# A change to a kernel

A Trainium2 kernel in raw Bass. Each change is traced through the code before it is run; then its result is given, and at the end why.

## The inputs

From the reference program:

~~~python
D_MODEL = 1024
BATCH = 1
SEQ = 1024
DEPTH = 1
DEC_BATCH = 8
DEC_SEQ = 4
PAST_LEN = 8192
PAGE_SIZE = 128
D_CONV = D_MODEL // 2
D_POOL = D_MODEL - D_CONV
D_MIX = D_CONV + D_POOL
CONV_WIDTH = 31
CONV_CTX = CONV_WIDTH - 1
CONV_HEADS = 8
POOL_WINDOWS = (2, 4, 8, 16)
N_POOL_GROUPS = len(POOL_WINDOWS)
POOL_GROUP = D_POOL // N_POOL_GROUPS
POOL_CTX = max(POOL_WINDOWS) - 1
N_MEM = 256
X_HEADS = 4
X_HEAD_DIM = D_MODEL // X_HEADS
D_FF = 4 * D_MODEL
LN_EPS = 1e-5
DN_ALPHA = (2.0 * DEPTH) ** 0.25
DN_BETA = (8.0 * DEPTH) ** -0.25
kernel_name = "hybrid_conv_pool_xattn_decoder_step"
_drawn_inputs = setup_inputs
def setup_inputs(seed: int = 0) -> dict:
    key = jax.random.key(seed)
    ks = iter(jax.random.split(key, 40))
    nrm = lambda shape, scale: jax.random.normal(next(ks), shape, jnp.float32) * scale
    d_in = 2 * D_CONV + D_POOL
    return {
        "x_prompt": nrm((BATCH, SEQ, D_MODEL), 1.0),
        "x_sample": nrm((DEC_BATCH, DEC_SEQ, D_MODEL), 1.0),
        "mem_prompt": nrm((BATCH, N_MEM, D_MODEL), 1.0),
        "cache_mem_k": nrm((DEPTH, DEC_BATCH, N_MEM, X_HEADS, X_HEAD_DIM), 1.0),
        "cache_mem_v": nrm((DEPTH, DEC_BATCH, N_MEM, X_HEADS, X_HEAD_DIM), DN_BETA),
        "state_conv": nrm((DEPTH, DEC_BATCH, CONV_CTX, D_CONV), 0.5),
        "state_pool": nrm((DEPTH, DEC_BATCH, POOL_CTX, D_POOL), 1.0),
        "w_in": nrm((DEPTH, D_MODEL, d_in), D_MODEL ** -0.5),
        "b_in": nrm((DEPTH, d_in), 0.02),
        "conv_w": nrm((DEPTH, CONV_WIDTH, D_CONV), CONV_WIDTH ** -0.5),
        "conv_b": nrm((DEPTH, D_CONV), 0.02),
        "gn_g": 1.0 + nrm((DEPTH, D_CONV), 0.02),
        "gn_b": nrm((DEPTH, D_CONV), 0.02),
        "pool_w": nrm((DEPTH, N_POOL_GROUPS, POOL_GROUP, POOL_GROUP), POOL_GROUP ** -0.5),
        "pool_scale": 1.0 + nrm((DEPTH, D_POOL), 0.1),
        "w_out": nrm((DEPTH, D_MIX, D_MODEL), D_MIX ** -0.5 * DN_BETA),
        "ln1_g": 1.0 + nrm((DEPTH, D_MODEL), 0.02),
        "ln1_b": nrm((DEPTH, D_MODEL), 0.02),
        "xq_w": nrm((DEPTH, D_MODEL, D_MODEL), D_MODEL ** -0.5),
        "xk_w": nrm((DEPTH, D_MODEL, D_MODEL), D_MODEL ** -0.5),
        "xv_w": nrm((DEPTH, D_MODEL, D_MODEL), D_MODEL ** -0.5 * DN_BETA),
        "xo_w": nrm((DEPTH, D_MODEL, D_MODEL), D_MODEL ** -0.5 * DN_BETA),
        "ln2_g": 1.0 + nrm((DEPTH, D_MODEL), 0.02),
        "ln2_b": nrm((DEPTH, D_MODEL), 0.02),
        "w1": nrm((DEPTH, D_MODEL, D_FF), D_MODEL ** -0.5),
        "b1": nrm((DEPTH, D_FF), 0.02),
        "w2": nrm((DEPTH, D_FF, D_MODEL), D_FF ** -0.5 * DN_BETA),
        "b2": nrm((DEPTH, D_MODEL), 0.02),
        "ln3_g": 1.0 + nrm((DEPTH, D_MODEL), 0.02),
        "ln3_b": nrm((DEPTH, D_MODEL), 0.02),
    }
def setup_inputs(seed=0):
    import zlib
    import numpy as np
    out = dict(_drawn_inputs(seed))
    spreads = {}
    factors = {'b_in': 2.689,
     'conv_b': 6.293,
     'gn_g': 21.4,
     'gn_b': 22.128,
     'ln1_g': 2.729,
     'ln1_b': 2.741,
     'ln2_g': 2.706,
     'ln2_b': 2.747,
     'b1': 4.62,
     'b2': 18.826,
     'ln3_g': 7.581,
     'ln3_b': 8.015,
     'pool_scale': 3.84}
    for name, (base, spread) in spreads.items():
        noise = np.random.default_rng([zlib.crc32(name.encode()), seed]).standard_normal(out[name].shape)
        drawn = base * np.exp(spread * noise) if base else spread * noise
        out[name] = __import__('jax').numpy.asarray(drawn.astype(out[name].dtype))
    for name, factor in factors.items():
        out[name] = (out[name] * factor).astype(out[name].dtype)
    return out
~~~

## The kernel

This version passes the check below. Parts that the changes do not touch are left out, as marked.

~~~python
from contextlib import ExitStack
import concourse.bass as bass
from concourse import mybir
P = 128
D = 1024
NB = D // P
TP = 1024
SB, ST = 8, 4
TS = SB * ST
T = TP + TS
D_CONV = 512
CB = D_CONV // P
# ... lines 13 to 16 left out
PCTX = 15
NMEM = 256
HEADS = 4
FF = 4096
# ... lines 21 to 30 left out
SLAB = NB * P
# ... lines 32 to 34 left out
DPEXT = ST + PCTX
BLK = 2 * T
S_IN, S_K, S_V, S_E1, S_E2, S_XQ, S_XO, S_FF = 0, 12, 20, 28, 32, 36, 44, 54
# ... lines 38 to 40 left out
NSLAB = S_FF + FFG * 2 * GB
GROWS = 3 * 2 * CB
# ... lines 43 to 49 left out
NPAR = _at
NCONST = 3 * P
# ... lines 52 to 57 stand in the diff
SCORE, TURNED, VALUES, DSCORE, DTURNED, DPICK = (6, 7, 0), (1, 4), (2, 5), 3, 5, 2
BY_CHUNK = {2: 0}
UP = FF // P
S_ST = S_FF + UP
GROUPS, UNITS = 6, 4
NU = GROUPS * UNITS
LAST = NSLAB - NB
# ... lines 65 to 72 stand in the diff
DEC_SLOT = [1 + n % 2 for n in range(8)] + [(n + 1) % 3 for n in range(8)]
def mapped(banks):
# ... lines 75 to 97 left out
def decoder_step(nc, hidden, xT, memT, slabs, pool_w, params, consts, conv_state, pool_state, dec_kv,
# ... lines 99 to 105 left out
    O_XH = BASE
    O_XL = O_XH + NB * T * 4
    O_Q = O_XL + NB * T * 4
    O_W = O_Q + NB * BLK * 4
    O_KV = O_W + 6 * SLAB * 4
# ... lines 111 to 114 left out
    def at(name, shape, dt, offset):
        return nc.alloc_sbuf_tensor_at(name, shape, dt, offset=offset)
    xh = at("x_high", [P, NB, T], f32r, O_XH)
    xl = at("x_low", [P, NB, T], f32r, O_XL)
    xf = at("x_full", [P, NB, T], f32, O_XL)
    q = at("mix", [P, NB, 2, T], f32r, O_Q)
    qf = at("mix_full", [P, NB, BLK], f32, O_Q)
# ... lines 122 to 148 left out
    sums = at("window_sums", [P, 2, T], f32, O_KV)
    acc = at("ffn_sum", [P, NB, T], f32, O_KV)
    relu = at("relu", [P, 2, T], f32, O_KV + NB * T * 4)
    s3 = at("ln3_scratch", [P, 4, T], f32, O_XH)
    par = at("params", [P, NPAR], f32, O_PAR)
    con = at("consts", [P, NCONST], f32, O_CON)
    out_high = at("w_out_high", [P, 2, SLAB], f32r, O_Q + CB * BLK * 4)
    out_low = at("w_out_low", [P, 2, SLAB], f32r, O_Q + CB * BLK * 4 + 2 * SLAB * 4)
# ... lines 157 to 161 left out
    forms_high = [at(f"form_high{i}", [P, 7, 2, HT], f32r, o) for i, o in enumerate((O_Q, O_XH))]
    forms_low = [at(f"form_low{i}", [P, 7, 2, HT], f32r, o + 14 * HT * 4) for i, o in enumerate((O_Q, O_XH))]
    forms_full = [at(f"form_full{i}", [P, 7, 2, HT], f32, o + 14 * HT * 4) for i, o in enumerate((O_Q, O_XH))]
# ... lines 165 to 171 stand in the diff
    inv128, inv64, ident = con[:, 0:P], con[:, P:2 * P], con[:, 2 * P:3 * P]
    def col(name, i=0, n=1):
# ... lines 174 to 176 left out
    ps = [banks[:, b, :] for b in range(8)]
    conv_sum = banks[:, 6:8, :].rearrange("p b n -> p (b n)")
    sems = {}
    def sem(name):
        if name not in sems:
            sems[name] = ctx.enter_context(nc.semaphore(name))
        return sems[name]
    full = [sem(f"bank_full{b}") for b in range(8)]
    free = [sem(f"bank_free{b}") for b in range(8)]
    split_done, used = sem("split_done"), sem("slab_used")
    class Own:
        def __init__(self, eng, name):
            self.eng, self.sem, self.n = eng, sem(name), 0
        def done(self, ins):
            ins.then_inc(self.sem, 1)
            self.n += 1
            return self.n
        def wait(self, n=None):
            self.eng.wait_ge(self.sem, self.n if n is None else n)
        def link(self, ins):
            self.done(ins)
            self.wait()
# ... lines 199 to 209 left out
    def slab_arrived(eng, stage, n, p, c, i, last=2):
        b = 3 * p + c
        if c == last:
# ... lines 213 to 216 left out
    def halves(w, p):
        return w[:, p, :].rearrange("p (a n) -> p a n", a=2)
# ... lines 219 to 231 stand in the diff
    def by_banks(ap):
        return ap.rearrange("p (b n) -> p b n", b=2)
    def form_order(i, G):
        by_dve = i in BY_DVE_FORMS
        order = BY_DVE_FORMS if by_dve else BY_POOL_FORMS
        return sem("form_low_dve" if by_dve else "form_low_pool"), len(order) * G + order.index(i) + 1
    ctx.enter_context(nc.allow_non_contiguous_dma(reason="the state's rows are short"))
    block = ctx.enter_context(nc.Block())
    @block.sync
    def _(sp):
        def load(n, p):
            sp.dma_start(raw[:, p, :], slabs[bass.ds(n, 1)].rearrange("a p n -> p (a n)")).then_inc(sem(f"raw_in{p}"), 16)
# ... lines 244 to 285 left out
        def load_next(n):
            sp.wait_ge(split_done, n - 1)
# ... lines 288 to 293 left out
        sp.wait_ge(full[VALUES[1]], FILLED["ATT"][VALUES[1]] + 8)
        load_dec(10, 0)
        for i in range(4):
            load_next(S_XO + 4 + i)
            load_dec(11 + i, 9 + i)
# ... lines 299 to 306 stand in the diff
                for p in range(2):
                    sp.wait_ge(sem(f"hidden_out{p}"), 32)
            elif G == 1:
                sp.wait_ge(used, S_ST)
                sp.wait_ge(sem("acc_set"), NB)
                for p in range(2):
                    sp.wait_ge(sem(f"hidden_out{p}"), 64)
            else:
                sp.wait_ge(sem("st_done"), 7 * UNITS * (G - 1))
            k = 4 * G
# ... lines 317 to 323 stand in the diff
                load_next(S_FF + 4 + j)
            hidden_out(j)
            if j == 9:
                forms_in(0)
        for U in range(NU):
            sp.wait_ge(sem("w_form_low"), 7 * U + 6)
            sp.wait_ge(sem("weight_sums"), 4 * (U + 1))
            load(S_ST + U + 2, U % 2)
            if U % UNITS == 0 and U // UNITS + 1 < GROUPS:
                forms_in(U // UNITS + 1)
            if U == NU - UNITS:
# ... lines 335 to 341 stand in the diff
            load(LAST + j, j % 2)
        for c, (a, z) in enumerate(CHUNKS[:2]):
            for h in range(2):
                sp.wait_ge(sem("x_norm"), NB * (6 + c) + 4 * (h + 1))
                f = slice(4 * h, 4 * h + 4)
                sp.dma_start(yT[:, f, a:z], acc[:, f, a:z]).then_inc(sem("y_out"), 16)
        a, z = CHUNKS[2]
        for k in range(4):
            f = slice(2 * k, 2 * k + 2)
            by_act, by_dve = (sum(j < 2 * k + 2 for j in done) for done in (BY_ACT, BY_DVE))
            sp.wait_ge(sem("y_by_act"), by_act)
            if by_dve:
                sp.wait_ge(sem("y_by_dve"), by_dve)
# ... lines 355 to 363 left out
    def _(pool):
        high_done = sem("high_done")
        own = Own(pool, "pool_own")
# ... lines 367 to 369 left out
        def split(n, p, turn, own=0, slots=(wh, wl), freed=None, at=None):
# ... lines 371 to 379 left out
        def splits(lo, hi):
            with pool.Fori(lo // 2, hi // 2) as i:
                for p in range(2):
                    split(2 * i + p, p, i, MEM_SLABS if lo >= S_E1 else 0)
# ... lines 384 to 526 left out
        pool.tensor_tensor(vl[:], vf[:], vh[:].bitcast(f32), ALU.subtract).then_inc(sem("kv_low"), 1)
# ... lines 528 to 530 left out
        pool.memset(inv64, 1.0 / D).then_inc(sem("inv_d_set"), 1)
        pool.tensor_scalar(minus128[:], inv128, -1.0, None, ALU.mult).then_inc(sem("minus_set"), 1)
        def out_split_low(n):
# ... lines 534 to 536 left out
            pool.tensor_tensor(low[:, slot, :], raw[:, slot, :], high[:, slot, :].bitcast(f32), ALU.subtract).then_inc(split_done, 1)
        def squares_added(c, lo, hi):
            a, z = CHUNKS[c]
# ... lines 540 to 546 stand in the diff
            for j in range(lo, hi):
                pool.wait_ge(sem("x_norm_high"), NB * (3 * (n - 1) + c) + j + 1)
                pool.tensor_tensor(xl[:, j, a:z], xf[:, j, a:z], xh[:, j, a:z].bitcast(f32), ALU.subtract)\
# ... lines 550 to 557 stand in the diff
        squares_added(2, 3, 5)
        ln_low(1, 0, 4)
        split(37, 1, 18, MEM_SLABS, freed=S_E2 + 2)
        squares_added(2, 5, 7)
        ln_low(1, 1)
        ln_low(1, 2)
        splits(38, 44)
        for c, (a, z) in enumerate(CHUNKS):
# ... lines 566 to 569 left out
            for b in range(2):
                ins = pool.tensor_tensor(xf[:, b, a:z], xh[:, b, a:z].bitcast(f32), xl[:, b, a:z].bitcast(f32), ALU.add)
# ... lines 572 to 612 left out
        split(S_FF + 2, 0, S_FF // 2 + 1, MEM_SLABS, freed=S_XO + 7)
        ln_low(2, 2)
        split(S_FF + 3, 1, S_FF // 2 + 1, MEM_SLABS, freed=S_XO + 8)
        def form_low(G, i):
            f = forms_full[G % 2][:, i]
            pool.wait_ge(sem("form_sums"), 4 * (G + 1))
            pool.wait_ge(sem("form_high"), 7 * G + FORM_HIGHS.index(i) + 1)
            pool.tensor_tensor(forms_low[G % 2][:, i], f, forms_high[G % 2][:, i].bitcast(f32), ALU.subtract)\
                .then_inc(sem("form_low_pool"), 1)
        def w_form_low(U, i):
            f = 7 * U + i
# ... lines 624 to 657 stand in the diff
        split(LATE + 1, 1, LAST // 2, MEM_SLABS, freed=S_ST)
        for j in range(2, NB):
            pool.wait_ge(sem("late_w_high"), j - 1)
# ... lines 661 to 670 stand in the diff
        for j in BY_POOL:
            pool.tensor_tensor(acc[:, j, a:z], acc[:, j, a:z], s3[:, 2, a:z], ALU.subtract).then_inc(sem("tail_centred"), 1)
        pool.wait_ge(sem("tail_rstd"), 1)
        for i, j in enumerate(BY_POOL):
            pool.wait_ge(sem("tail_centred"), i + 1)
            pool.tensor_tensor(acc[:, j, a:z], acc[:, j, a:z], s3[:, 0, a:z], ALU.mult).then_inc(sem("tail_scaled"), 1)
    @block.tensor
    def _(pe):
# ... lines 679 to 685 left out
        def slab_chunk(stage, p, c, i, parts, a, z, ready, signal, slots=(wh, wl)):
            b = 3 * p + c
            take(b, FREED[stage][b] + i)
            for k in range(NB):
# ... lines 690 to 693 left out
                last = product(ps[b][:, 0:z - a], slots[0][:, p, w], slots[1][:, p, w], high, low, k == 0, k == NB - 1)
# ... lines 695 to 728 left out
        with pe.Fori(0, 4) as i:
            for p in range(2):
                pe.wait_ge(sem("split_half"), 2 * i + p + 1)
                take(3 * p, FREED["K"][3 * p] + i)
                for k in range(NB):
# ... lines 734 to 736 left out
                    last = product(ps[3 * p][:, 0:NMEM], wh[:, p, w], wl[:, p, w], mem[:, 0, k], mem[:, 1, k], k == 0, k == 7)
# ... lines 738 to 752 left out
        for i in range(4):
            for p in range(2):
                pe.wait_ge(sem("split_half"), S_V - S_K + 2 * i + p + 1)
                for mt in range(2):
# ... lines 757 to 763 left out
                    for k in range(4):
# ... lines 765 to 767 left out
                        last = product(ps[b][:, o:o + 256], mem[:, 0, 4 * p + k, m], mem[:, 1, 4 * p + k, m],
# ... lines 769 to 773 left out
        def half_chunk(stage, p, turn, k0, m, c, ready=None, slots=(wh, wl), pivoted=False):
# ... lines 775 to 777 left out
            for k in range(4):
# ... lines 779 to 781 left out
                last = product(ps[b][:, 0:z - a], slots[0][:, p, w], slots[1][:, p, w], *q_parts(k0 + k, a, z), k == 0,
                               k == 3 and not pivoted)
            if pivoted:
                pe.wait_ge(sem("first_round"), c + 1)
                last = pe.matmul(ps[b][:, 0:z - a], minus128[:], first_round[:, a:z], start=False, stop=True)
            last.then_inc(used if b == 5 else full[b], 1)
        def half_slab(stage, n, p, turn, k0, blocks=(0, 1), ready=None):
# ... lines 789 to 798 left out
        def gn_variances(i):
# ... lines 800 to 802 left out
            for c, (a, z) in enumerate(CHUNKS):
                row = 2 * (CB * c + i)
                w = col("half", GROWS - 2 - row, GROWS)
                last = pe.matmul(ps[6][0:GROWS, 0:z - a], w, qf[:, i, T + a:T + z], start=(i == 0 and c == 0),
# ... lines 807 to 829 left out
        half_slab("E1D", S_E1 + 3, 1, 0, CB, blocks=(1,))
        def ln_stats(n, c):
            a, z = CHUNKS[c]
            src = s
            last_square = squares[:, NB - 1, a:z] if n == 1 else src[:, 3, a:z]
            pe.wait_ge(sem("inv_d_set"), 1)
            late = n == 2 and c == 2
# ... lines 837 to 860 stand in the diff
                    pe.wait_ge(split_done, S_E2 + turn + 1)
# ... lines 862 to 878 left out
        def scores(t):
            pe.wait_ge(sem("q_low"), CHUNK_OF[t] + 1)
            for h in range(HEADS):
# ... lines 882 to 886 left out
                for k in range(2):
                    f = 2 * h + k
                    tok = slice(t * P, (t + 1) * P)
                    last = product(ps[b][:, o:o + NMEM], q[:, f, 0, tok], q[:, f, 1, tok], kh[:, f, :], kl[:, f, :],
# ... lines 891 to 893 left out
        def prob_transposes(i, hh):
            for t in range(2):
# ... lines 896 to 898 left out
                for j in range(4):
                    m = (4 * hh + j) * P
                    last = pe.transpose(ps[b][:, j * P:(j + 1) * P], prob[:, t, m:m + P], ident)
                last.then_inc(full[b], 1)
        def values(i, hh):
            pe.wait_ge(sem("prob_t_low"), 2 * (2 * i + hh) + 2)
            for f in range(4):
# ... lines 906 to 908 left out
                for mt in range(2):
                    w = slice((4 * hh + f) * P, (4 * hh + f + 1) * P)
                    j = 2 * (f // 2) + mt
                    last = product(ps[b][:, (f % 2) * 2 * P:(f % 2 + 1) * 2 * P], vh[:, mt, w], vl[:, mt, w],
# ... lines 913 to 919 left out
        def dec_scores(n):
# ... lines 921 to 925 left out
            for f in range(2):
                for j in range(4):
                    last = pe.matmul(ps[DSCORE][32 * j:32 * j + 32, g * NMEM:(g + 1) * NMEM], qz[:, 2 * h + f, 4 * g + j, :],
# ... lines 929 to 1063 left out
        def unit_product(U, i):
# ... lines 1065 to 1067 left out
            pe.wait_ge(sem("w_form_low"), f + 1)
# ... lines 1069 to 1072 left out
            else:
                pe.wait_ge(sem("st_added"), f - 3)
            for c in range(2):
                out = ps[2 * k + c][:, 0:HT // 2]
                t = slice(c * HT // 2, (c + 1) * HT // 2)
                for kb in range(2):
                    w = slice(kb * P, (kb + 1) * P)
                    last = product(out, wh_forms[:, f % 8, w], wl_forms[:, f % 8, w], forms_high[b][:, i, kb, t],
                                   forms_low[b][:, i, kb, t], kb == 0, kb == 1)
            last.then_inc(sem("st_done"), 1)
        for U in range(NU):
# ... lines 1084 to 1093 stand in the diff
            high, low, slot = (wh, wl, j) if j < 2 else (late_high, late_low, j - 2)
            if c == 0:
                pe.wait_ge(split_done, LATE + j + 1)
            if c == 0 and j < 2:
                pe.wait_ge(sem("st_added"), 7 * NU - 3 + b // 2)
            take(b, FREED["W2"][b] + j // 2)
            for k in range(NB):
                if j == 0:
                    hidden_ready(c, k)
                w = slice(k * P, (k + 1) * P)
                last = product(ps[b][:, 0:z - a], high[:, slot, w], low[:, slot, w], *q_parts(k, a, z), k == 0, k == NB - 1)
            last.then_inc(used if c == 2 else full[b], 1)
        def pivot_3(c):
            a, z = CHUNKS[c]
# ... lines 1108 to 1114 stand in the diff
            a, z = CHUNKS[c]
# ... lines 1116 to 1129 stand in the diff
                if j == 1:
                    pivot_3(c)
# ... lines 1132 to 1134 left out
    @block.scalar
    def _(act):
        own = Own(act, "act_own")
        for i, (f, a, z) in enumerate(PIECES):
            act.wait_ge(sem(f"x_in{i}"), 16)
            act.copy(xh[:, f, a:z], xf[:, f, a:z]).then_inc(sem("x_high"), 1)
# ... lines 1141 to 1489 left out
        def form_high(G, *which):
            for i in which:
                if i in (0, 5, 6):
                    act.wait_ge(sem("forms_in"), 64 * (G + 1))
                else:
                    act.wait_ge(sem("form_sums"), 4 * G + {2: 1, 3: 2, 1: 3, 4: 4}[i])
                act.copy(forms_high[G % 2][:, i], forms_full[G % 2][:, i]).then_inc(sem("form_high"), 1)
        def w_form_high(U, i):
# ... lines 1498 to 1502 left out
            if i in (0, 4, 5):
                act.wait_ge(*unit_raw(U))
# ... lines 1505 to 1552 stand in the diff
        late_w_high(3)
# ... lines 1554 to 1567 left out
            affine(c - 1, 1)
# ... lines 1569 to 1575 stand in the diff
        act.wait_ge(sem("ln_var"), 9)
        act.copy(s3[:, 0, a:z], ps[5][:, 0:z - a]).then_inc(sem("tail_rstd"), 1)
        for j in BY_ACT:
# ... lines 1579 to 1582 left out
            act.activation(acc[:, j, a:z], acc[:, j, a:z], ACT.Identity, scale=col("ln3_g", j), bias=col("ln3_b", j))\
                .then_inc(sem("y_by_act"), 1)
    @block.vector
    def _(dve):
        own = Own(dve, "dve_own")
        stt, tt, ts = dve.scalar_tensor_tensor, dve.tensor_tensor, dve.tensor_scalar
# ... lines 1589 to 1762 left out
        def ln_1():
            variance, centre, invert, scale = norm_parts(1, s)
            def join(j, c):
# ... lines 1766 to 1771 left out
                tt(xf[:, j, a:z], xf[:, j, a:z], ps[b][:, 0:z - a], ALU.add).then_inc(free[b], 1)
                dve.wait_ge(free[b], FREED["E2"][b] + turn + 1)
                if j == 0:
                    b = 6 + c % 2
                    dve.wait_ge(full[b], FILLED["C1"][b] + c // 2 + 1)
                    tt(xf[:, 0, a:z], xf[:, 0, a:z], ps[b][:, 0:z - a], ALU.add).then_inc(sem("row_joined"), 1)
                else:
                    dve.sem_inc(sem("row_joined"), 1)
            def add(j, c):
                a, z = CHUNKS[c]
# ... lines 1782 to 1797 stand in the diff
            variance(0)
            centre(0, 0)
            blocks(1, 3, 4)
            invert(0)
            blocks(1, 4, 5)
            scale(0, 0)
            blocks(1, 5, 6)
            centre(0, 1)
            blocks(1, 6, 7)
# ... lines 1807 to 1988 left out
        def form_sums(G, *which):
            f = forms_full[G % 2]
            terms = {2: (3, 6, ALU.add), 3: (0, 3, ALU.subtract), 1: (2, 0, ALU.subtract), 4: (5, 1, ALU.subtract)}
            for i in which:
                x, y, op = terms[i]
                if i == 2:
                    dve.wait_ge(sem("forms_in"), 64 * (G + 1))
                else:
                    dve.wait_ge(sem("form_sums"), 4 * G + {3: 1, 1: 2, 4: 3}[i])
                tt(f[:, i], f[:, x], f[:, y], op).then_inc(sem("form_sums"), 1)
        def form_low(G, i):
            dve.wait_ge(sem("form_sums"), 4 * (G + 1))
# ... lines 2001 to 2020 stand in the diff
                      acc[:, u, 0:HT], acc[:, u, HT:T])[i]
            dve.wait_ge(sem("st_done"), 7 * U + i + 1)
            out, y = by_banks(target), pair(7 * U + i)
            if i in (0, 1, 3) and U < UNITS:
                dve.tensor_copy(out, y).then_inc(sem("st_added"), 1)
            else:
# ... lines 2027 to 2046 stand in the diff
                dve.wait_ge(free[3 * p + c], FREED["W1"][3 * p + c] + j // 2 + 1)
                tt(relu[:, p, a:z], relu[:, p, a:z], relu[:, p, a:z], ALU.mult).then_inc(sem("square"), 1)
            if j < NB:
                own.link(ts(acc[:, j, :], xh[:, j, :].bitcast(f32), ALPHA, col("b2", j), ALU.mult, ALU.add))
                ins = stt(acc[:, j, :], xl[:, j, :].bitcast(f32), ALPHA, acc[:, j, :], ALU.mult, ALU.add)
                if j >= UNITS:
# ... lines 2053 to 2083 stand in the diff
            if j == 0:
                dve.sem_inc(sem("ln3_first"), 1)
                return
            if j == 1:
                dve.wait_ge(full[6 + c % 2], FILLED["C3"][6 + c % 2] + c // 2 + 1)
# ... lines 2089 to 2104 stand in the diff
            variance(c - 1)
# ... lines 2106 to 2130 left out
def kernel(x_prompt, x_sample, mem_prompt, cache_mem_k, cache_mem_v, state_conv, state_pool,
# ... lines 2132 to 2140 left out
    def blocks(w, k=NB):
# ... lines 2142 to 2179 left out
    args, fed = {}, {}
    for name, a in arrays.items():
        fed[name + "_in"] = np.ascontiguousarray(a)
# ... lines 2183 to 2189 stand in the diff
    y = got["yT"].transpose(2, 1, 0).reshape(T, D)
    k = got["kT"].transpose(2, 1, 0).reshape(1, 1, NMEM, HEADS, D // HEADS)
# ... lines 2192 to 2197 left out
~~~

## The check

Each version is built for the chip and then run in the instruction-level simulator with its race detector on. The run must end, and the outputs must be finite and agree with the reference within bounds. A version can fail by a data race, a semaphore race, a deadlock, NaN or inf, wrong values, a read of memory that it has not written, or a refusal by the build. The simulator fills memory that was never written with NaN and refuses most reads of bytes that still belong to an earlier tile.

## Change 1, to the kernel above

~~~diff
--- before.py
+++ after.py
@@ -52,6 +52,8 @@
 CHUNK_OF = [0, 0, 0, 1, 1, 1, 2, 2]
 SIX = {b: 1 for b in range(6)}
 LN_MEAN = {6: 2, 7: 1}
+ROWS = (NB, NB, NB - 1)
+SUMMED = (0, 7, 14, 20)
 def times(n, banks):
     return {b: n * k for b, k in banks.items()}
 LINEAR = (times(4, SIX), (2, 5))
@@ -65,8 +67,9 @@
 LATE = LAST - NU
 HT = T // 2
 FORMS = ("11", "s2", "s1", "s3", "s4", "12", "22")
-FORM_HIGHS = (0, 5, 6, 2, 3, 1, 4)
-BY_DVE_FORMS, BY_POOL_FORMS = (2, 3, 1), (0, 5, 6, 4)
+FORM_HIGHS = (0, 2, 5, 6, 3, 1, 4)
+KEPT = UP - NB
+BY_DVE_FORMS, BY_POOL_FORMS = (2, 1, 3), (0, 4, 5, 6)
 BY_ACT, BY_DVE, BY_POOL = (0, 1, 2, 6, 7), (3, 4, 5), (6, 7)
 SECOND = (0, 1, 2, 3, 6, 7, 4, 5)
 SAMPLE_AT = (4, 6, 4, 0)
@@ -165,7 +168,8 @@
     sums_1 = at("product_1_sums", [P, UNITS, HT], f32, O_KV + NB * T * 4)
     sums_6 = at("product_6_sums", [P, UNITS, HT], f32, O_Q + 28 * HT * 4)
     sums_7 = at("product_7_sums", [P, UNITS, HT], f32, O_XH + 28 * HT * 4)
-    weight_sums = at("weight_sums", [P, 4, 256], f32, O_KV + NB * T * 4 + 2 * T * 4)
+    weight_sums = at("weight_sums", [P, 2, 3, 256], f32, O_KV + NB * T * 4 + 2 * T * 4)
+    unit_high = at("unit_high", [P, 2, T], f32r, O_Q + 28 * HT * 4)
     small = at("small", [P, 80], f32, O_SMALL)
     ones = at("ones", [P, 1], f32, O_SMALL + 320)
     poolw = qf[:, CB - 1, BLK - PB * P:BLK]
@@ -219,13 +223,17 @@
     wh_forms = wh[:].rearrange("p b (s n) -> p (b s) n", s=4)
     wl_forms = wl[:].rearrange("p b (s n) -> p (b s) n", s=4)
     def weight_source(U, i):
-        quarter = {0: 0, 4: 3, 5: 2}
+        quarter = {0: 0, 3: 1, 4: 3, 5: 2}
         if i in quarter:
             return raw[:, U % 2, quarter[i] * 256:(quarter[i] + 1) * 256]
-        return weight_sums[:, {2: 0, 1: 1, 3: 2, 6: 3}[i], :]
+        return weight_sums[:, U % 2, {2: 0, 1: 1, 6: 2}[i], :]
     def unit_raw(U):
         n = S_ST + U
         return sem(f"raw_in{U % 2}"), 16 * (n // 2 + 1 - MEM_SLABS // 4)
+    def units_out(j):
+        return 16 * (j // 2 + 1) + 16 * max(0, (j - KEPT) // 2 + 1)
+    def squared(j):
+        return 3 * j + max(0, j - KEPT)
     def pair(f):
         k = 2 * (f % 4)
         return banks[:, k:k + 2, 0:HT // 2]
@@ -299,8 +307,10 @@
         load_dec(15, 13)
         def hidden_out(j):
             p = j % 2
-            sp.wait_ge(sem("square"), 3 * (j + 1))
+            sp.wait_ge(sem("square"), squared(j + 1))
             sp.dma_start(hidden[:, j, :], relu[:, p, :]).then_inc(sem(f"hidden_out{p}"), 16)
+            if j >= KEPT:
+                sp.dma_start(hidden[:, j + NB, :], unit_high[:, p, :].bitcast(f32)).then_inc(sem(f"hidden_out{p}"), 16)
         def forms_in(G):
             b = G % 2
             if G == 0:
@@ -317,7 +327,8 @@
             for i, lo, t in ((6, k + 2, HT), (3, k, HT), (0, k, 0), (5, k + 2, 0)):
                 sp.dma_start(forms_full[b][:, i], hidden[:, lo:lo + 2, t:t + HT]).then_inc(sem("forms_in"), 16)
         def last_hidden_in(j):
-            sp.dma_start(qf[:, j, T:BLK], hidden[:, UP - NB + j, :]).then_inc(sem("forms_in"), 16)
+            for h, n in ((0, UP + j), (1, KEPT + j)):
+                sp.dma_start(qf[:, j, h * T:h * T + T], hidden[:, n, :]).then_inc(sem("forms_in"), 16)
         loads(S_XO + 8, S_FF + 4)
         for j in range(UP):
             if j < UP - 2:
@@ -335,7 +346,7 @@
                 sp.wait_ge(sem("st_done"), 7 * (NU - UNITS))
                 for j in range(NB - 1):
                     last_hidden_in(j)
-        sp.wait_ge(sem("sums_joined"), 7 * UNITS - 4)
+        sp.wait_ge(sem("sums_joined"), 4 * UNITS)
         last_hidden_in(NB - 1)
         for j in range(2, NB):
             sp.wait_ge(split_done, LATE + j - 1)
@@ -540,7 +551,7 @@
             for j in range(lo, hi):
                 pool.wait_ge(sem("row_squared"), NB * c + j + 1)
                 if j > 1:
-                    pool.wait_ge(sem("row_added"), 6 * c + j - 1)
+                    pool.wait_ge(sem("row_added"), SUMMED[c] + j - 1)
                 pool.tensor_tensor(s[:, 1, a:z], s[:, 1, a:z], squares[:, j, a:z], ALU.add).then_inc(sem("row_added"), 1)
         def ln_low(n, c, lo=0, hi=NB):
             a, z = CHUNKS[c]
@@ -550,8 +561,8 @@
                     .then_inc(sem("x_norm_low"), 1)
         for n in range(S_E2 + 1, S_E2 + 4):
             out_split_low(n)
-        squares_added(0, 1, 7)
-        squares_added(1, 1, 7)
+        squares_added(0, 1, NB)
+        squares_added(1, 1, NB)
         ln_low(1, 0, 0, 4)
         squares_added(2, 1, 3)
         split(36, 0, 18, MEM_SLABS, freed=S_E2 + 1)
@@ -624,34 +635,21 @@
             pool.wait_ge(sem("w_form_high"), f + 1)
             pool.tensor_tensor(wl_forms[:, f % 8, :], weight_source(U, i), wh_forms[:, f % 8, :].bitcast(f32), ALU.subtract)\
                 .then_inc(sem("w_form_low"), 1)
-        def hidden_low(j):
-            pool.wait_ge(sem("form_high"), 7 * GROUPS + (j + 1))
-            pool.tensor_tensor(q[:, j, 1, :], qf[:, j, T:BLK], q[:, j, 0, :].bitcast(f32), ALU.subtract)\
-                .then_inc(sem("form_low_pool"), 1)
         splits(S_FF + 4, S_FF + 18)
         form_low(0, 0)
+        form_low(0, 4)
+        splits(S_FF + 18, S_FF + 20)
         form_low(0, 5)
-        splits(S_FF + 18, S_FF + 20)
         form_low(0, 6)
-        form_low(0, 4)
         splits(S_FF + 20, S_ST)
         for U in range(NU):
             G = U // UNITS
             for i in range(7):
                 w_form_low(U, i)
-                if U % UNITS == 3 and G + 1 < GROUPS:
-                    if i == 4:
-                        form_low(G + 1, 0)
-                    if i == 6:
-                        form_low(G + 1, 5)
-                if U % UNITS == 0 and G:
-                    if i == 1:
-                        form_low(G, 6)
-                    if i == 4:
-                        form_low(G, 4)
-                if U >= NU - 3 and i in (2, 5):
-                    hidden_low(2 * (U - NU + 3) + i // 5)
-        hidden_low(6)
+                if U % UNITS == 3 and G + 1 < GROUPS and i == 5:
+                    form_low(G + 1, 0)
+                if U % UNITS == 0 and G and i in (0, 3, 6):
+                    form_low(G, 4 + i // 3)
         pool.wait_ge(sem("st_done"), 7 * NU - 4)
         split(LATE, 0, LAST // 2, MEM_SLABS, freed=S_ST)
         pool.wait_ge(sem("st_done"), 7 * NU)
@@ -661,10 +659,10 @@
             pool.tensor_tensor(late_low[:, j - 2, :], raw[:, j % 2, :], late_high[:, j - 2, :].bitcast(f32), ALU.subtract)\
                 .then_inc(split_done, 1)
         for c, (a, z) in enumerate(CHUNKS):
-            for j in range(1, NB - 1):
+            for j in range(1, ROWS[c]):
                 pool.wait_ge(sem("row_squared"), 24 + (NB * c + j + 1))
                 if j > 1:
-                    pool.wait_ge(sem("row_added"), 18 + (6 * c + j - 1))
+                    pool.wait_ge(sem("row_added"), 20 + (SUMMED[c] + j - 1))
                 pool.tensor_tensor(s3[:, 1, a:z], s3[:, 1, a:z], s3[:, 2 + j % 2, a:z], ALU.add).then_inc(sem("row_added"), 1)
         a, z = CHUNKS[2]
         pool.wait_ge(sem("tail_mean"), 1)
@@ -837,24 +835,29 @@
             if late:
                 pe.wait_ge(sem("ln_d_late"), NB)
             elif n == 1:
-                pe.wait_ge(sem("row_summed"), 6 * (c + 1))
+                pe.wait_ge(sem("row_summed"), SUMMED[c + 1])
                 pe.wait_ge(sem("row_joined"), NB * (c + 1))
             else:
                 pe.wait_ge(sem("ln_d7"), BY_CHUNK[n] + c + 1)
             take(c, FREED[f"T{n}"][c])
-            pe.matmul(ps[c][:, 0:z - a], inv64, src[:, 0, a:z], start=True, stop=False)
-            pe.matmul(ps[c][:, 0:z - a], inv64, xf[:, SECOND[-1] if n == 2 and c == 2 else NB - 1, a:z], start=False, stop=True).then_inc(full[c], 1)
+            whole = n == 1 and c < 2
+            last = pe.matmul(ps[c][:, 0:z - a], inv64, src[:, 0, a:z], start=True, stop=whole)
+            if not whole:
+                last = pe.matmul(ps[c][:, 0:z - a], inv64, xf[:, SECOND[-1] if late else NB - 1, a:z], start=False, stop=True)
+            last.then_inc(full[c], 1)
             if late:
                 pe.wait_ge(sem("ln_sq_late"), NB)
                 pe.wait_ge(sem("ln_sq_late_used"), NB - 2)
             elif n == 1:
                 pe.wait_ge(sem("row_squared"), NB * (c + 1))
-                pe.wait_ge(sem("row_added"), 6 * (c + 1))
+                pe.wait_ge(sem("row_added"), SUMMED[c + 1])
             else:
                 pe.wait_ge(sem("ln_sq7"), BY_CHUNK[n] + c + 1)
             take(3 + c, FREED[f"T{n}"][3 + c])
-            pe.matmul(ps[3 + c][:, 0:z - a], inv64, src[:, 1, a:z], start=True, stop=False)
-            pe.matmul(ps[3 + c][:, 0:z - a], inv64, last_square, start=False, stop=True).then_inc(full[3 + c], 1)
+            last = pe.matmul(ps[3 + c][:, 0:z - a], inv64, src[:, 1, a:z], start=True, stop=whole)
+            if not whole:
+                last = pe.matmul(ps[3 + c][:, 0:z - a], inv64, last_square, start=False, stop=True)
+            last.then_inc(full[3 + c], 1)
         for c, (a, z) in enumerate(CHUNKS):
             for turn in range(4):
                 if c == 0:
@@ -1084,10 +1087,8 @@
             for i in range(7):
                 unit_product(U, i)
         def hidden_ready(c, k):
-            if c == 0 and k < NB - 1:
-                pe.wait_ge(sem("form_low_pool"), 4 * GROUPS + (k + 1))
-            elif c == 0:
-                pe.wait_ge(sem("form_low_dve"), 3 * GROUPS + (1))
+            if c == 0 and k in (0, NB - 1):
+                pe.wait_ge(sem("forms_in"), 64 * GROUPS + (32 * NB if k else 32 * (NB - 1)))
         def down_chunk(j, c):
             a, z = CHUNKS[c]
             b = 3 * (j % 2) + c
@@ -1108,7 +1109,7 @@
             b = 6 + c % 2
             pe.wait_ge(sem("ln3_first"), c + 1)
             if c:
-                pe.wait_ge(sem("row_summed"), 18 + (6 * c))
+                pe.wait_ge(sem("row_summed"), 20 + (SUMMED[c]))
             take(b, FREED["C3"][b] + c // 2)
             pe.matmul(ps[b][:, 0:z - a], inv128, acc[:, 0, a:z], start=True, stop=True).then_inc(full[b], 1)
         def stats_3(c):
@@ -1116,14 +1117,19 @@
             mean, var = ps[c][:, 0:z - a], ps[3 + c][:, 0:z - a]
             take(c, FREED["T3"][c])
             take(3 + c, FREED["T3"][3 + c])
-            pe.wait_ge(sem("row_summed"), 18 + (6 * (c + 1)))
-            pe.matmul(mean, inv64, s3[:, 0, a:z], start=True, stop=False)
-            pe.wait_ge(sem("row_added"), 18 + (6 * (c + 1)))
-            pe.matmul(var, inv64, s3[:, 1, a:z], start=True, stop=False)
+            whole = c < 2
+            pe.wait_ge(sem("row_summed"), 20 + (SUMMED[c + 1]))
+            means = pe.matmul(mean, inv64, s3[:, 0, a:z], start=True, stop=whole)
+            pe.wait_ge(sem("row_added"), 20 + (SUMMED[c + 1]))
+            variances = pe.matmul(var, inv64, s3[:, 1, a:z], start=True, stop=whole)
             pe.wait_ge(sem("row_joined"), 24 + (NB * (c + 1)))
-            pe.matmul(mean, inv64, acc[:, NB - 1, a:z], start=False, stop=True).then_inc(full[c], 1)
+            if not whole:
+                means = pe.matmul(mean, inv64, acc[:, NB - 1, a:z], start=False, stop=True)
+            means.then_inc(full[c], 1)
             pe.wait_ge(sem("row_squared"), 24 + (NB * (c + 1)))
-            pe.matmul(var, inv64, s3[:, 3, a:z], start=False, stop=True).then_inc(full[3 + c], 1)
+            if not whole:
+                variances = pe.matmul(var, inv64, s3[:, 3, a:z], start=False, stop=True)
+            variances.then_inc(full[3 + c], 1)
         for c in range(3):
             for j in range(NB):
                 down_chunk(j, c)
@@ -1505,48 +1511,38 @@
             else:
                 act.wait_ge(sem("weight_sums"), 4 * U + {2: 1, 3: 2, 1: 3, 6: 4}[i])
             act.copy(wh_forms[:, f % 8, :], weight_source(U, i)).then_inc(sem("w_form_high"), 1)
-        def hidden_high(*blocks):
-            for j in blocks:
-                act.wait_ge(sem("forms_in"), 64 * GROUPS + (112 if j < 7 else 128))
-                act.copy(q[:, j, 0, :], qf[:, j, T:BLK]).then_inc(sem("form_high"), 1)
         for j in range(UP):
             p = j % 2
             for c, (a, z) in enumerate(CHUNKS):
                 b = slab_arrived(act, "W1", S_FF + j, p, c, j // 2)
                 if c == 0 and j >= 2:
-                    act.wait_ge(sem(f"hidden_out{p}"), 16 * (j // 2))
+                    act.wait_ge(sem(f"hidden_out{p}"), units_out(j - 2))
                 act.activation(relu[:, p, a:z], ps[b][:, 0:z - a], ACT.Relu, bias=col("b1", j)).then_inc(free[b], 1)
             if j == 14:
                 form_high(0, *FORM_HIGHS)
+            if j >= KEPT:
+                act.wait_ge(sem("square"), squared(j) + 3)
+                act.copy(unit_high[:, p, :], relu[:, p, :]).then_inc(sem("unit_high"), 1)
         for U in range(NU):
             G = U // UNITS
             for i in range(7):
                 w_form_high(U, i)
-                if U % UNITS == 3 and G + 1 < GROUPS:
-                    if i == 1:
-                        form_high(G + 1, 0, 5, 6)
-                    if i == 3:
-                        form_high(G + 1, 2, 3)
-                    if i == 5:
-                        form_high(G + 1, 1, 4)
-                if U >= NU - 3 and i in (1, 4):
-                    hidden_high(2 * (U - NU + 3) + i // 4)
-                if U == NU - 1 and i == 5:
-                    hidden_high(6)
-        hidden_high(7)
+                turn = {(2, 0): 0, (2, 3): 2, (2, 5): 5, (2, 6): 6, (3, 0): 3, (3, 2): 1, (3, 4): 4}.get((U % UNITS, i))
+                if turn is not None and G + 1 < GROUPS:
+                    form_high(G + 1, turn)
         def late_w_high(j):
             n = LAST + j
             act.wait_ge(sem(f"raw_in{j % 2}"), 16 * (n // 2 + 1 - MEM_SLABS // 4))
             act.wait_ge(sem("st_done"), 7 * NU)
             if j >= 6:
-                act.wait_ge(sem("sums_joined"), 7 * UNITS)
+                act.wait_ge(sem("sums_joined"), 4 * UNITS)
             act.copy(late_high[:, j - 2, :], raw[:, j % 2, :]).then_inc(sem("late_w_high"), 1)
         def square_3(c, lo, hi):
             a, z = CHUNKS[c]
             for j in range(lo, hi):
                 act.wait_ge(sem("row_joined"), 24 + (NB * c + j + 1))
                 if j >= 3:
-                    act.wait_ge(sem("row_added"), 18 + (6 * c + j - 2))
+                    act.wait_ge(sem("row_added"), 20 + (SUMMED[c] + j - 2))
                 act.activation(s3[:, 2 + j % 2 if j else 1, a:z], acc[:, j, a:z], ACT.Square).then_inc(sem("row_squared"), 1)
         mean_square, std, affine = ln_parts(3, s3, acc)
         late_w_high(2)
@@ -1569,7 +1565,7 @@
         square_3(2, 7, NB)
         a, z = CHUNKS[2]
         mean_square(2)
-        act.wait_ge(sem("row_added"), 18 + (18))
+        act.wait_ge(sem("row_added"), 20 + (SUMMED[3]))
         act.copy(s3[:, 2, a:z], ps[2][:, 0:z - a]).then_inc(sem("tail_mean"), 1)
         std(2)
         act.wait_ge(sem("tail_inverted"), 1)
@@ -1782,16 +1778,16 @@
                 y = ps[6 + c % 2][:, 0:z - a]
                 dve.wait_ge(sem("row_joined"), NB * c + j + 1)
                 if j > 1:
-                    dve.wait_ge(sem("row_summed"), 6 * c + j - 1)
-                tt(y if j < 6 else s[:, 0, a:z], y if j > 1 else xf[:, 0, a:z], xf[:, j, a:z], ALU.add)\
+                    dve.wait_ge(sem("row_summed"), SUMMED[c] + j - 1)
+                tt(y if j < ROWS[c] - 1 else s[:, 0, a:z], y if j > 1 else xf[:, 0, a:z], xf[:, j, a:z], ALU.add)\
                     .then_inc(sem("row_summed"), 1)
-                if j == 6:
-                    dve.wait_ge(sem("row_summed"), 6 * (c + 1))
+                if j == ROWS[c] - 1:
+                    dve.wait_ge(sem("row_summed"), SUMMED[c + 1])
                     dve.sem_inc(free[6 + c % 2], 1)
             def blocks(c, lo, hi):
                 for j in range(lo, hi):
                     join(j, c)
-                    if 0 < j < 7:
+                    if 0 < j < ROWS[c]:
                         add(j, c)
             blocks(0, 0, NB)
             blocks(1, 0, 3)
@@ -2001,20 +1997,19 @@
             dve.wait_ge(sem("form_high"), 7 * G + FORM_HIGHS.index(i) + 1)
             tt(forms_low[G % 2][:, i], forms_full[G % 2][:, i], forms_high[G % 2][:, i].bitcast(f32), ALU.subtract)\
                 .then_inc(sem("form_low_dve"), 1)
-        def unit_weight_sums(U):
+        def unit_weight_sums(U, *which):
             b11, b12, b21, b22 = (raw[:, U % 2, k * 256:(k + 1) * 256] for k in range(4))
-            t1, t2, t3, t4 = (weight_sums[:, k, :] for k in range(4))
-            dve.wait_ge(*unit_raw(U))
-            if U:
-                dve.wait_ge(sem("w_form_low"), 7 * U)
-            else:
-                dve.wait_ge(sem("acc_set"), NB)
-            tt(t1, b12, b11, ALU.subtract).then_inc(sem("weight_sums"), 1)
-            tt(t3, b22, b12, ALU.subtract).then_inc(sem("weight_sums"), 1)
-            dve.wait_ge(sem("weight_sums"), 4 * U + 2)
-            tt(t2, t3, b11, ALU.add).then_inc(sem("weight_sums"), 1)
-            dve.wait_ge(sem("weight_sums"), 4 * U + 3)
-            tt(t4, b21, t2, ALU.subtract).then_inc(sem("weight_sums"), 1)
+            t1, t2, t4 = (weight_sums[:, U % 2, k, :] for k in range(3))
+            for k in which:
+                if k:
+                    dve.wait_ge(sem("weight_sums"), 4 * U + k)
+                else:
+                    dve.wait_ge(*unit_raw(U))
+                    if U > 1:
+                        dve.wait_ge(sem("w_form_low"), 7 * (U - 1))
+                out, x, y, op = ((t1, b12, b11, ALU.subtract), (b12, b22, b12, ALU.subtract), (t2, b12, b11, ALU.add),
+                                 (t4, b21, t2, ALU.subtract))[k]
+                tt(out, x, y, op).then_inc(sem("weight_sums"), 1)
         def add_product(U, i):
             u = U % UNITS
             target = (sums_1[:, u, :], sums_6[:, u, :], acc[:, 4 + u, HT:T], sums_7[:, u, :], acc[:, 4 + u, 0:HT],
@@ -2027,20 +2022,19 @@
                 tt(out, out, y, ALU.add).then_inc(sem("st_added"), 1)
         def join(u, i):
             first, sixth, seventh = sums_1[:, u, :], sums_6[:, u, :], sums_7[:, u, :]
-            c11, c12, c21, c22 = (acc[:, b, t] for b, t in ((u, slice(0, HT)), (4 + u, slice(0, HT)), (u, slice(HT, T)),
-                                                            (4 + u, slice(HT, T))))
-            sums = {2: ((sixth, first),), 3: ((seventh, sixth),), 4: ((c12, sixth), (c12, c22), (c22, seventh)),
-                    5: ((c11, first),), 6: ((c21, seventh),)}[i]
-            n = 7 * u + {2: 0, 3: 1, 4: 2, 5: 5, 6: 6}[i]
-            dve.wait_ge(sem("st_added"), 7 * (NU - UNITS + u) + i + 1)
-            for x, y in sums:
-                if n:
-                    dve.wait_ge(sem("sums_joined"), n)
-                tt(x, x, y, ALU.add).then_inc(sem("sums_joined"), 1)
-                n += 1
-        def hidden_low(j):
-            dve.wait_ge(sem("form_high"), 7 * GROUPS + (j + 1))
-            tt(q[:, j, 1, :], qf[:, j, T:BLK], q[:, j, 0, :].bitcast(f32), ALU.subtract).then_inc(sem("form_low_dve"), 1)
+            c11, c12 = acc[:, u, 0:HT], acc[:, 4 + u, 0:HT]
+            out, x, y = {1: (c11, c11, first), 2: (sixth, sixth, first), 3: (first, seventh, sixth), 4: (c12, c12, sixth)}[i]
+            dve.wait_ge(sem("st_added"), 7 * (NU - UNITS + u) + (i if i < 3 else i + 1))
+            if i > 1:
+                dve.wait_ge(sem("sums_joined"), 4 * u + i - 1)
+            tt(out, x, y, ALU.add).then_inc(sem("sums_joined"), 1)
+        def join_first(u):
+            dve.wait_ge(sem("st_added"), 7 * (NU - UNITS + u + 1))
+            dve.wait_ge(sem("sums_joined"), 4 * UNITS)
+            own.link(tt(acc[:, 4 + u, 0:HT], acc[:, 4 + u, 0:HT], acc[:, 4 + u, HT:T], ALU.add))
+        def join_last(u):
+            for b in (4 + u, u):
+                own.done(tt(acc[:, b, HT:T], acc[:, b, HT:T], sums_1[:, u, :], ALU.add))
         for j in range(UP):
             p = j % 2
             for c, (a, z) in enumerate(CHUNKS):
@@ -2053,31 +2047,39 @@
                     own.link(ins)
                     ins = tt(acc[:, j, 0:HT], acc[:, j, 0:HT], acc[:, j, HT:T], ALU.subtract)
                 ins.then_inc(sem("acc_set"), 1)
+            if j >= KEPT:
+                dve.wait_ge(sem("unit_high"), j - KEPT + 1)
+                tt(relu[:, p, :], relu[:, p, :], unit_high[:, p, :].bitcast(f32), ALU.subtract).then_inc(sem("square"), 1)
             if j == 13:
                 form_sums(0, 2, 3, 1, 4)
             if j in (16, 17, 18):
                 form_low(0, BY_DVE_FORMS[j - 16])
+        dve.wait_ge(sem("acc_set"), NB)
+        unit_weight_sums(0, 0, 1, 2, 3)
+        unit_weight_sums(1, 0, 1, 2, 3)
         for p in range(2):
-            dve.wait_ge(sem(f"hidden_out{p}"), 16 * UP // 2)
-        unit_weight_sums(0)
+            dve.wait_ge(sem(f"hidden_out{p}"), units_out(UP - 1))
         for U in range(NU):
             G, r = divmod(U, UNITS)
             for i in range(7):
                 add_product(U, i)
-                if i == 0 and U + 1 < NU:
-                    unit_weight_sums(U + 1)
+                if U + 2 < NU and i in (3, 4, 5):
+                    unit_weight_sums(U + 2, *((0, 1), (2,), (3,))[i - 3])
                 if G + 1 < GROUPS:
-                    if (r, i) in ((1, 2), (1, 4), (2, 1), (2, 3)):
-                        form_sums(G + 1, {(1, 2): 2, (1, 4): 3, (2, 1): 1, (2, 3): 4}[r, i])
-                    if r == 3 and i in (0, 2, 4):
-                        form_low(G + 1, BY_DVE_FORMS[i // 2])
-                elif i >= 2:
+                    turn = {(1, 1): 2, (1, 6): 3, (2, 1): 1, (2, 2): 4}.get((r, i))
+                    if turn is not None:
+                        form_sums(G + 1, turn)
+                    turn = {(2, 6): 2, (3, 1): 1, (3, 6): 3}.get((r, i))
+                    if turn is not None:
+                        form_low(G + 1, turn)
+                elif 1 <= i <= 4:
                     join(r, i)
-        hidden_low(7)
         variance, centre, invert, scale = norm_parts(3, s3, acc)
         def block_3(c, j):
             a, z = CHUNKS[c]
             pivot, total = ps[6 + c % 2][:, 0:z - a], ps[7 - c % 2][:, 0:z - a]
+            if c == 0 and j >= UNITS:
+                join_first(j - UNITS)
             b = slab_arrived(dve, "W2", LATE + j, j % 2, c, j // 2)
             tt(acc[:, j, a:z], acc[:, j, a:z], ps[b][:, 0:z - a], ALU.add).then_inc(free[b], 1)
             dve.wait_ge(free[b], FREED["W2"][b] + j // 2 + 1)
@@ -2089,16 +2091,19 @@
             for i in ((0, 1) if j == 1 else (j,)):
                 tt(acc[:, i, a:z], acc[:, i, a:z], pivot, ALU.subtract).then_inc(sem("row_joined"), 1)
             dve.wait_ge(sem("row_joined"), 24 + (NB * c + j + 1))
-            if j < 7:
+            if j < ROWS[c]:
                 if j > 1:
-                    dve.wait_ge(sem("row_summed"), 18 + (6 * c + j - 1))
-                tt(total if j < 6 else s3[:, 0, a:z], total if j > 1 else acc[:, 0, a:z], acc[:, j, a:z], ALU.add)\
+                    dve.wait_ge(sem("row_summed"), 20 + (SUMMED[c] + j - 1))
+                tt(total if j < ROWS[c] - 1 else s3[:, 0, a:z], total if j > 1 else acc[:, 0, a:z], acc[:, j, a:z], ALU.add)\
                     .then_inc(sem("row_summed"), 1)
-            else:
+            if j == NB - 1:
+                dve.wait_ge(sem("row_summed"), 20 + (SUMMED[c + 1]))
                 dve.sem_inc(free[6 + c % 2], 1)
         def blocks_3(c, lo, hi):
             for j in range(lo, hi):
                 block_3(c, j)
+                if c == 0 and j >= UNITS:
+                    join_last(j - UNITS)
         blocks_3(0, 0, NB)
         for c in (1, 2):
             blocks_3(c, 0, 3)
@@ -2183,7 +2188,7 @@
         args[name] = nc.dram_tensor(name + "_in", a.shape, mb.dt.float32, kind="ExternalInput").ap()
     for name, shape in outs.items():
         args[name] = nc.dram_tensor(name + "_res", shape, mb.dt.float32, kind="ExternalOutput").ap()
-    args["hidden"] = nc.dram_tensor("hidden", (P, UP, T), mb.dt.float32, kind="Internal").ap()
+    args["hidden"] = nc.dram_tensor("hidden", (P, UP + NB, T), mb.dt.float32, kind="Internal").ap()
     decoder_step(nc, **args)
     r = run(nc, [fed], core_ids=[0]).results[0]
     got = {name: np.asarray(r[name + "_res"]) for name in outs}
~~~

### Trace

1. The diff in order.
 - Constants: `ROWS`, `SUMMED` and `KEPT = UP - NB = 24`, plus new orders of the forms.
 - Buffers: `weight_sums` becomes [P,2,3,256]. `unit_high` is added at `O_Q + 28*HT*4`. Quarter 1 of `raw` becomes the source of weight form 3.
 - Counts: `units_out` and `squared` are new.
 - SP: a second DMA per hidden block for j >= 24, two DMAs per `last_hidden_in`, and new `sums_joined` thresholds.
 - Pool: `squares_added` and the stats sums change length, form lows are re-placed, and `hidden_low` is removed.
 - PE: row statistics use one matmul when c < 2, and `hidden_ready` now waits on `forms_in`.
 - ACT: `hidden_high` is removed, `unit_high` copies are added, and form highs are spread out.
 - DVE: weight sums run two units ahead, `join` is rewritten, and `join_first` and `join_last` are added.
 - DRAM: `hidden` gains NB blocks.

2. Row counts. Chunks 0 and 1 add rows 1..7 (7 each) and chunk 2 adds 1..6. The running totals are 0, 7, 14, 20, which equal `SUMMED`. The second phase starts at 20. The pool's pieces for chunk 2, `(1,3)`, `(3,5)`, `(5,7)`, make 6. `square_3` for row j waits for `row_added` up to row j-2, the last reader of that slot. PE gives `stop=whole` to the single matmul, and chunk 2 keeps its second matmul. `pivot_3(1)` waits for 27, the last use of the total in bank 7. These counts close.

3. `unit_high`. HT = 528, so the offset is 59136 bytes and the end is 59136 + 8448 = 67584, exactly the end of the mix region. It shares block 7 with `sums_6`. Does a DMA still read it when `add_product(0, 1)` writes? DVE first waits for `units_out(31) = 16*16 + 16*4 = 320`. Each parity has 16 + 4 DMAs, so 320 is the full total. Slot reuse at j = 26 waits for `units_out(24) = 224`, which is 13 + 1 DMAs. Closed.

4. `square`. Before block 24 the count is 72. ACT waits for `squared(24) + 3 = 75`, copies, and increments `unit_high`. DVE waits for 1, subtracts, and the count is 76. SP waits for `squared(25) = 76`. For j = 31, ACT waits for 93 + 7 + 3 = 103 and SP for 104. No cycle, and the relu slot is read by the copy before the subtraction overwrites it.

5. Weight sums. k = 0 reads b12. k = 1 overwrites b12 with b22 - b12 after waiting for `4*U + 1`. k = 2 and k = 3 follow by the same chain. ACT reads quarter 1 for i = 3 after `4*U + 2`. Can the load of U+2 overwrite the slot early? SP waits for `w_form_low >= 7*U + 6` and `weight_sums >= 4*(U + 1)`, and i = 0, 3, 4, 5 lie within those six. `weight_sums[:, U % 2]` is rewritten for U+2 after `w_form_low >= 7*(U + 1)`. At DVE's (U,3) that wait needs weight form 6 of unit U, whose sums are already made. The slab for U+2 is loaded before `forms_in` in the same SP trip, so no cycle appears. `weight_sums` grows by 2048 bytes. The end of its region is left out.

6. Form orders. ACT's turns give 0, 2, 5, 6, 3, 1, 4, which is `FORM_HIGHS`. DVE's lows give 2, 1, 3 and the pool's give 0, 4, 5, 6, both in list order. DVE's low of form 1 at (3,1) needs ACT's turn at (3,2), and ACT gets there on weights already summed. The pool's low of form 0 at (3,5) needs the fourth form sum, made at (2,2). Closed.

7. Joins. The last group does c11 += first, sixth += first, first = seventh + sixth, and c12 += sixth. They have `st_added` thresholds of +1, +2, +4, +5, and each but the first also waits for the previous `sums_joined`. That totals 16 = `4*UNITS`. `join_first` adds the still unjoined c22 to c12. `join_last` adds seventh + sixth + first to c22 and c21. This equals the removed arithmetic. Chunk 0 ends before HT going by `CHUNK_OF` and the bank limit, so `join_last` touches only later columns. `own.link` in the next `join_first` covers the earlier `own.done` pairs. The last pair is followed on the same queue by block 0 of chunk 1, which waits for its own `free` increment.

8. `sums_6` and `last_hidden_in(7)`. Its last readers are the i = 4 joins, and SP waits for 16. The addresses are safe.

9. `forms_in` at the end. Six groups of four DMAs give 384. At U = 20 SP waits for `st_done >= 140` and issues 14 DMAs, for blocks 0 to 6, worth 224. It later waits for `sums_joined >= 16` and issues two more on the same semaphore, worth 32. PE waits for 384 + 224 = 608 at k = 0 and for 640 at k = 7. Who proves that 608 was reached before block 7's pair is issued?

10. SP waits for `w_form_low`, `weight_sums` and `sums_joined`, and none of these waits for the 14 DMAs' own count. Before the change, `hidden_high` on ACT waited for 384 + 112 at U = 21. Later weight forms on ACT, then PE, then DVE, led to `sums_joined >= 24`. That chain put the wait ahead of block 7's DMA, and the change removes it. PE's wait of 608 comes after its last unit product, while SP's issue depends on DVE having added product (23,4), so the pair may already be in flight.

11. Does the common SP queue order the increments? The Trainium skill's DMA page says that completion is not FIFO per issuing engine. It adds that two DMAs in flight on one semaphore can fill each other's count. If nothing else orders them, 32 increments from block 7 could stand in for 32 missing ones from blocks 0 to 6, and PE could read `q_parts(k)` unlanded. The wait of 640 is the full total, but PE reaches it only at k = 7, after k = 0..6 have been read.

12. Are the earlier `forms_in` waits also open? ACT's wait for 384 lies before weight forms needed for `st_done >= 140`, so those stay closed. Only 608 is in question.

13. The data for the final product. `hidden[:, UP + j]` is the high of block 24 + j and `hidden[:, KEPT + j]` its low. Both are written before DVE's wait for 320, which precedes every `st_added`. The low is now stored through the f32 view `relu` and read as f32r through `q`. The rounding difference on a low part is tiny. Whether the builder wants an f32r producer is not shown, and the Trainium skill does not say.

14. Weighing. Counts, joins, and buffer reuse close. The one fault in the printed lines is likely PE's wait for 608, if increments of two unordered sets of DMAs can meet it. It would then yield stale data only on some schedules, but a detector of semaphore races should report it on every one. The f32 producer of an f32r operand is a smaller risk. The forecast is a semaphore race at `hidden_ready`. The doubt is whether the detector treats one queue's DMAs as ordered.

Verdict before the run: it fails with a semaphore race (chance of passing: 42 in 100).

### Result

The version read memory that it had not written, or went out of bounds.

~~~text
RuntimeError: Attempt to read data for sbuf tensor mix_52 (id: 9) accessed memory that's potentially conflicting with
  - mix_full_53 (line 119, 
~~~

## Trying a fix

The message, cut after "line 119,", says that a read through `mix_52`, the tensor behind `q`, met bytes still belonging to `mix_full_53`, the tensor behind `qf`. The removed `hidden_high` and `hidden_low` wrote both halves of a block through `q`. Now `last_hidden_in` writes them through `qf`, and `down_chunk` reads them by `q_parts`, likely through `q`. Step 13 saw only the dtype. The DMA has to write through `q`, viewed as f32 so that SP's DMA does not cast; reading through `qf` would give the matmul a tensor with many f32 writers. Steps 9 to 11 leave a doubt as well: whether 32 increments of block 7 can fill PE's 608 for blocks 0 to 6. If they are ordered neither after that wait nor after the increments counted, PE must wait for 640 first.

~~~diff
--- before.py
+++ after.py
@@ -329,5 +329,5 @@
         def last_hidden_in(j):
             for h, n in ((0, UP + j), (1, KEPT + j)):
-                sp.dma_start(qf[:, j, h * T:h * T + T], hidden[:, n, :]).then_inc(sem("forms_in"), 16)
+                sp.dma_start(q[:, j, h, :].bitcast(f32), hidden[:, n, :]).then_inc(sem("forms_in"), 16)
         loads(S_XO + 8, S_FF + 4)
         for j in range(UP):
@@ -1088,6 +1088,6 @@
                 unit_product(U, i)
         def hidden_ready(c, k):
-            if c == 0 and k in (0, NB - 1):
-                pe.wait_ge(sem("forms_in"), 64 * GROUPS + (32 * NB if k else 32 * (NB - 1)))
+            if c == 0 and k == 0:
+                pe.wait_ge(sem("forms_in"), 64 * GROUPS + 32 * NB)
         def down_chunk(j, c):
             a, z = CHUNKS[c]
~~~

The same bytes are written, now owned by `q` when PE reads them. The total of `forms_in` is 384 + 224 + 32 = 640, so the one wait counts everything. It adds no cycle: block 7's DMAs need only the joins, which need unit products that PE has already issued. The risks are a build rule against an f32 DMA feeding an f32r operand, and a fault in the last phase that the stopped run never reached. Chance of passing: 71 in 100.

The patched version passed the check.

The passing run bears out the naming cause, since only the first hunk changes the tensor that the DMA writes; that hunk moves no byte differently and only satisfies the checker. The body of `q_parts` is left out and the message is cut short, so that the refused read is PE's is inferred. The 640 wait would cure the hazard that step 10 suspects, but no run tested it on a chip. It gives up the overlap of block 7's load with k = 0 to 6. "PE must wait for 640 first" is too strong: SP could wait for 608 before that load. "need only the joins" omits SP's `w_form_low` and `weight_sums` waits.

## Why change 1 failed

The deciding rule is that bytes belong to the tensor that wrote them. It comes from the message and the check's text, not from a skill page.

Before the change, ACT's copy and the subtraction wrote `q` after each load under `qf`. The addresses agree under both names, so for this fault only the checker objects. The patched version still stores the low part from the f32 `relu`, and it passed.

The trace in hindsight. Step 13 went wrong. It followed the data from `hidden` into "`q`" and asked only about rounding and an f32r producer. It never quoted the destination, `qf[:, j, h * T:h * T + T]`, so it assumed that equal addresses made the write count for `q`. Beside it, the removed `act.copy(q[:, j, 0, :], qf[:, j, T:BLK])` showed that the passing kernel loaded under `qf` and produced `q` by compute. Step 8, "The addresses are safe", is true of the order of the reads and the write, but it too does not ask under which tensor name block 7 is written.

Steps 9 to 11 leave open whether the 608 wait is ambiguous. But step 14 calls the 608 wait "The one fault in the printed lines", which is false, since the `qf` destination is printed too. Its forecast that a detector should report that wait is borne out by no run: the failing run names another fault, and the patched version no longer has the wait.

To carry over. Under this check, for most reads, whatever last writes an operand's bytes, a DMA or a compute instruction, must write them through the tensor that the consumer reads or a view of it, not through another tensor at the same address. Look for this where a change removes a compute copy and lets a DMA fill an operand directly.
